# A change to a kernel

A Trainium2 kernel in Tile for eight cores. Each change is traced through the code before it is run; then its result is given, and at the end why.

## The inputs

From the reference program:

~~~python
D_MODEL = 1024
BATCH = 1
SEQ = 128
DEPTH = 1
DEC_BATCH = 1
DEC_SEQ = 256
PAST_LEN = 128
GRID_W = 64
D_MIX = D_MODEL
D_RNN = D_MIX // 2
D_FOURIER = D_MIX - D_RNN
RNN_HEADS = 8
RNN_HEAD_DIM = D_RNN // RNN_HEADS
CONV_W = 4
CONV_LEFT = 2
RG_C = 8.0
FOURIER_GROUPS = 4
FOURIER_GROUP_DIM = D_FOURIER // FOURIER_GROUPS
D_IN = 2 * D_RNN + D_FOURIER
N_GROUPS = 4
EXPERTS_PER_GROUP = 4
N_EXPERTS = N_GROUPS * EXPERTS_PER_GROUP
TOP_K = 2
D_EXPERT = D_MODEL // 2
ALPHA = (2.0 * DEPTH) ** 0.25
BETA = (8.0 * DEPTH) ** -0.25
LN_EPS = 1e-5
N_MOD = 6
kernel_name = "hybrid_rglru_fnet_hmoe_flow_step"
~~~

The reference program's inputs, by name, type and shape, before any split over the cores:

~~~text
x_prompt: bfloat16 [1, 128, 1024]
x_sample: bfloat16 [1, 256, 1024]
state_rglru: bfloat16 [1, 1, 2, 512]
c: bfloat16 [1, 1024]
c_ctx: bfloat16 [1024]
ln_in_g: bfloat16 [1024]
ln_in_b: bfloat16 [1024]
w_ada: bfloat16 [1, 1024, 6144]
b_ada: bfloat16 [1, 6144]
w_in: bfloat16 [1, 1024, 1536]
conv_w: bfloat16 [1, 4, 512]
conv_b: bfloat16 [1, 512]
rg_wa: bfloat16 [1, 2, 8, 64, 64]
rg_ba: bfloat16 [1, 2, 512]
rg_wi: bfloat16 [1, 2, 8, 64, 64]
rg_bi: bfloat16 [1, 2, 512]
rg_lam: bfloat16 [1, 2, 512]
fn_w: bfloat16 [1, 4, 128, 128]
fn_b: bfloat16 [1, 512]
w_out: bfloat16 [1, 1024, 1024]
ln1_g: bfloat16 [1, 1024]
ln1_b: bfloat16 [1, 1024]
router_g_w: bfloat16 [1, 1024, 4]
router_g_b: bfloat16 [1, 4]
router_e_w: bfloat16 [1, 1024, 16]
router_e_b: bfloat16 [1, 16]
ex_w_gate: bfloat16 [1, 16, 1024, 512]
ex_w_up: bfloat16 [1, 16, 1024, 512]
ex_w_down: bfloat16 [1, 16, 512, 1024]
ln2_g: bfloat16 [1, 1024]
ln2_b: bfloat16 [1, 1024]
~~~

## The kernel

This version passes the check below. Parts that the changes do not touch are left out, as marked.

~~~python
import numpy as np
import concourse.bass as bass
from concourse import mybir
A = mybir.AluOpType
AF = mybir.ActivationFunctionType
X = mybir.AxisListType.X
BF, F32, F16, I32, U32 = (mybir.dt.bfloat16, mybir.dt.float32, mybir.dt.float16,
                          mybir.dt.int32, mybir.dt.uint32)
GROUPS = [list(range(8))]
ALPHA = float(2.0 ** 0.25)
EPS = 1e-5
CAP = 112
def input_shard_spec():
    ax = ("core_a", "core_b", "hbm")
    return {
        "c": (None, ax), "c_ctx": (ax,), "state_rglru": (None, None, None, ax),
        "w_ada": (None, ax, None), "conv_w": (None, None, ax), "conv_b": (None, ax),
        "rg_wa": (None, None, ax, None, None), "rg_ba": (None, None, ax),
        "rg_wi": (None, None, ax, None, None), "rg_bi": (None, None, ax),
        "rg_lam": (None, None, ax),
        "fn_w": (None, ("core_a", "core_b"), None, "hbm"), "fn_b": (None, ax),
        "ex_w_gate": (None, ax, None, None), "ex_w_up": (None, ax, None, None),
        "ex_w_down": (None, ax, None, None),
    }
def _pos_embed():
    n, d = 256, 1024
    r = np.repeat(np.arange(4, dtype=np.float32), 64)
    col = np.tile(np.arange(64, dtype=np.float32), 4)
    q = d // 4
    freqs = (1.0 / (np.float32(10000.0) ** (np.arange(q, dtype=np.float32) / np.float32(q)))).astype(np.float32)
    ar, ac = r[:, None] * freqs[None], col[:, None] * freqs[None]
    return np.concatenate([np.sin(ar), np.cos(ar), np.sin(ac), np.cos(ac)], -1).astype(np.float32)
def _tables():
# ... lines 34 to 46 left out
    def dft(n):
        k = np.arange(n, dtype=np.float64)
        ang = 2 * np.pi * ((k[:, None] * k[None]) % n) / n
        return np.cos(ang) / np.sqrt(n), np.sin(ang) / np.sqrt(n)
    c1, s1 = dft(128)
    c2, s2 = dft(256)
    iota = np.tile(1 + np.arange(128)[None], (128, 1))
# ... lines 54 to 57 left out
    return ptab, sel, cst, np.concatenate([np.eye(128), np.tile(np.eye(64), (2, 2))], 1).astype(np.float16)
def kernel(tc, ins, outs):
    nc = tc.nc
    V, S, P, T, SP = nc.vector, nc.scalar, nc.gpsimd, nc.tensor, nc.sync
# ... lines 62 to 70 left out
    def after(ins_, *deps):
        for d in deps:
            tc.add_manual_dep(ins_.ins, d.name if hasattr(d, "name") else d.ins.name,
                              mybir.DependencyInfo(mybir.DependencyClass.Sync, mybir.DependencyReason.DATA),
                              reason="release")
        return ins_
    with tc.sbuf_pool(name="p", bufs=1) as pool, tc.psum_pool(name="ps", bufs=8) as pp:
        def sb(shape, dt, name, tag=None):
            return pool.tile(shape, dt, name=name, tag=tag or name)
        def ps(dt=F32, name="b"):
            return pp.tile([128, 512 if dt == F32 else 1024], dt, name=name, tag="b")
# ... lines 82 to 88 left out
        with tc.collective(replica_groups=GROUPS, sems=14,
                           shared_outs=[m1r[:], m2r[:], mixr[:], hall[:], cmb[:], y2r[:], fin[:]]) as cc:
            left = list(cc.sems)
            def exchange(out, in_, **kw):
                s = left.pop(0)
                inc = cc.remote_dma_broadcast_einops(out, in_, remote_sem=s, **kw)
                sent = cc.last_trigger
                cc.wait_inc(s, inc, acquire=[out])
                return sent
            ET = mybir.EngineType
# ... lines 99 to 102 left out
def body(nc, tc, ins, outs, sb, ps, after, exchange, off, tabs, bufs):
    V, S, P, T, SP = nc.vector, nc.scalar, nc.gpsimd, nc.tensor, nc.sync
    ptab_d, sel_d, cst_d, eye_d, ncst = tabs
    m1r, m2r, mixr, hall, cmb, y2r, fin = bufs
    def flat(t):
        return t[:].rearrange("p k q -> p (k q)")
    def bc(ap2, n):
        return ap2.unsqueeze(2).to_broadcast([ap2.shape[0], ap2.shape[1], n])
    def bk(ap2, n=8):
        return ap2.unsqueeze(1).to_broadcast([128, n, 48])
# ... lines 113 to 120 left out
    prm2 = sb([8, 128], BF, "prm2")
    prm3 = sb([25, 128], BF, "prm3")
    wi = sb([128, 8, 256], BF, "wi")
    wi_d = ins["w_in"][0].rearrange("(k p) f -> p k f", p=128)
    S.dma_start(out=cT[:, 1:2], in_=ins["c"][0].rearrange("(p f) -> p f", f=1))
    S.dma_start(out=lam[:], in_=ins["rg_lam"][0].rearrange("d (c f) -> (d c) f", f=1))
# ... lines 127 to 133 left out
    P.dma_start(out=eye2[:], in_=eye_d[:])
    def prm_load(E, t_, nm, i):
        src = ins[nm][:] if len(ins[nm].shape) == 1 else ins[nm][0]
        n = src.shape[0] // 128
        return E.dma_start(out=t_[i:i + n, :], in_=src.rearrange("(k p) -> k p", p=128))
# ... lines 139 to 142 left out
        P.dma_start(out=prm2[3:7, 64 * h:64 * h + 64], in_=ins["conv_w"][0])
# ... lines 144 to 150 left out
    SP.dma_start(out=wi[:, :, 0:64], in_=wi_d[:, :, bass.ds(spid * 64 + 512, 64)])
    eyeb = sb([128, 128], BF, "eyeb")
    onesw = sb([128, 128], BF, "onesw")
    ones16 = sb([128, 128], F16, "ones16")
# ... lines 155 to 157 left out
    wr = sb([128, 8, 24], F32, "wr")
    rb = sb([1, 24], F32, "rb")
    one1 = sb([1, 48], F32, "one1")
    io16u = sb([48, 16], U32, "io16u")
# ... lines 162 to 170 left out
    V.memset(one1[:], 1.0)
    V.memset(rb[:], -1e30)
    V.memset(wr[:], 0.0)
    V.memset(epst[:], EPS)
    def load_table(func):
        S.activation(dmy[:], dmy[:], func)
    def keep_warm(n, rhs=None):
        pw_ = ps(name="warmps")
        for _ in range(n):
            T.matmul(pw_[:, 0:512], lhsT=warm[:, 0:128], rhs=(rhs or warm)[:], start=True, stop=True)
    W = 386
    wabf = sb([128, 2, 128], BF, "wabf")
    pad = sb([128, W + 3], F16, "pad")
    mixb = sb([128, 8, 50], F16, "mixb")
    init = sb([128, 1], F32, "init")
# ... lines 186 to 190 left out
    junk = sb([128, 1024], BF, "junk")
    rstd = sb([128, 3], F32, "rstd")
    ce = sb([128, 2], F32, "ce")
    cs = sb([128, 2], F16, "cs")
# ... lines 195 to 197 left out
    xT = sb([128, 8, 384], F16, "xT")
    S.activation(ce[:], cT[:], AF.Exp, scale=-1.0)
    V.tensor_scalar(out=sp[:, 0:1], in0=lam[:], scalar1=-1.0, scalar2=None, op0=A.mult)
    V.tensor_tensor(out=sp[:, 1:2], in0=sp[:, 0:1], in1=lam[:], op=A.max)
    V.tensor_scalar(out=ce[:], in0=ce[:], scalar1=1.0, scalar2=None, op0=A.add)
    S.activation(sp[:, 2:3], sp[:, 1:2], AF.Exp, scale=-1.0)
    V.reciprocal(ce[:], ce[:])
    V.tensor_tensor(out=cs[:], in0=cT[:], in1=ce[:], op=A.mult)
    V.tensor_scalar(out=sp[:, 3:4], in0=sp[:, 2:3], scalar1=1.0, scalar2=None, op0=A.add)
# ... lines 207 to 217 left out
    m1s = sb([128, 32], F32, "m1s")
    S.activation(m1s[:], pm[:, 0:32], AF.Copy)
    S.activation(eyeb[:], eye[:], AF.Copy)
    P.memset(wabf[:], 0.0)
    P.memset(pad[:], 0.0)
    mod1_sent = exchange(m1r[:], m1s[:], repeat="R p f -> S p R f")
    def load(o_, i_):
        return after(SP.dma_start(out=o_, in_=i_), mod1_sent)
# ... lines 226 to 229 left out
    pt = ps(BF, "pt")
    prmT = sb([128, 104], F32, "prmT")
    keep_warm(2)
    tq = [ps(F16, "tq%d" % h) for h in range(2)]
    tq2 = [ps(BF, "tq2%d" % h) for h in range(2)]
    for j in range(2):
# ... lines 236 to 241 left out
        V.tensor_scalar(out=nmb[:, j:j + 1], in0=xsum[:, j, 0:1], scalar1=xsum[:, j, 1:2], scalar2=-1.0 / 32768, op0=A.add, op1=A.mult)
        S.activation(junk[:], xh[:, j], AF.Square, bias=nmb[:, j:j + 1], scale=1.0 / 32, accum_out=mv[:, j, 1:2])
        if j == 0:
            T.transpose(pt[:, 0:64], prm[:], eyeb[0:64, 0:64])
            S.activation(prmT[:, 0:64], pt[:, 0:64], AF.Copy)
            keep_warm(2)
    for k in range(8):
        T.transpose(tq2[k > 4][:, 128 * k:128 * k + 128], xs[:, 2, 128 * k:128 * k + 128], eyeb[:])
    def vec(i):
        c_ = 8 * i + (48 if i > 1 else 0)
        return prmT[:, c_:c_ + 8]
    badaT = prmT[:, 16:64]
    m1 = sb([128, 16, 2], F32, "m1")
    G1 = sb([128, 8, 2], F32, "G1")
    B1 = sb([128, 8, 2], F32, "B1")
    GB = sb([128, 8, 2, 2], F16, "GB")
    V.tensor_reduce(out=m1[:].rearrange("p b c -> p (b c)"), in_=m1r[:].rearrange("p r f -> p f r"), axis=X, op=A.add)
    V.tensor_tensor(out=m1[:], in0=m1[:], in1=bc(badaT[:, 0:16], 2), op=A.add)
    V.scalar_tensor_tensor(out=G1[:], in0=m1[:, 8:16], scalar=1.0, in1=bc(vec(0), 2), op0=A.add, op1=A.mult)
    P.tensor_scalar(out=GB[:, :, :, 0], in0=G1[:], scalar1=-1.0, scalar2=None, op0=A.mult)
    P.tensor_scalar(out=m1[:, 8:16], in0=m1[:, 8:16], scalar1=1.0, scalar2=None, op0=A.add)
    P.tensor_tensor(out=B1[:], in0=m1[:, 8:16], in1=bc(vec(1), 2), op=A.mult)
    P.tensor_tensor(out=GB[:, :, :, 1], in0=B1[:], in1=m1[:, 0:8], op=A.add)
    P.tensor_scalar(out=stc[:, 0:2, 0], in0=nmb[:], scalar1=-32.0, scalar2=None, op0=A.mult)
    T.transpose(pt[:, 96:104], prm2[:], eyeb[0:8, 0:8])
    for h in range(2):
        V.bn_stats(out=st6[:, h], in_=xs[:, 2, 512 * h:512 * h + 512])
    V.bn_aggr(out=mv[:, 2], in_=st6[:])
    def scaled(k, c_):
        t_ = slice(0, 256) if c_ else slice(256, 384)
        i_ = tq[k // 4][:, 256 * (k % 4):256 * (k % 4) + 256] if c_ else tq2[k > 4][:, 128 * k:128 * k + 128]
        if k < (4 if c_ else 5):
            S.activation(xT[:, k, t_], i_, AF.Copy, scale=G1[:, k, c_:c_ + 1])
        else:
            V.tensor_scalar(out=xT[:, k, t_], in0=i_, scalar1=G1[:, k, c_:c_ + 1], scalar2=None, op0=A.mult)
    R = sb([3, 384], F16, "R")
    rbc = sb([128, 384], F32, "rbc")
    pick = sb([3, 128], F16, "pick")
    rowc = sb([128, 2, 4], F16, "rowc")
    rows = sb([2, 2, 2, 128], F16, "rows")
    prb, pst, prt = ps(name="prb"), ps(F16, "pst"), [ps(F16, "prt%d" % h) for h in range(2)]
    prow, u1s, u1p = [ps(name="prow%d" % h) for h in range(2)], ps(name="u1s"), ps(name="u1p")
    P.tensor_copy(out=pick[:], in_=eye[0:3, 2:3].to_broadcast([3, 128]))
    keep_warm(3)
    def bias_rows(p_):
        for k in range(8):
            T.matmul(prow[p_][:, 0:4], lhsT=wi[:, k, 128 * p_:128 * p_ + 128], rhs=GB[:, k].rearrange("p c i -> p (c i)"), start=(k == 0), stop=(k == 7))
    def bias_turn(p_):
        for c_ in range(2):
            T.transpose(prt[p_][0:2, 128 * c_:128 * c_ + 128], rowc[:, p_, 2 * c_:2 * c_ + 2], eye[:])
    def u1(o_, t_, ks, first):
        for i, k in enumerate(ks):
            T.matmul(o_, lhsT=wi[:, k, 0:128], rhs=xT[:, k, t_], start=(first and i == 0), stop=False)
    bias_rows(0)
    for k in range(3):
        scaled(k, 1)
    S.activation(prmT[:, 96:104], pt[:, 96:104], AF.Copy)
    S.activation(rowc[:, 0], prow[0][:, 0:4], AF.Copy)
    S.activation(rstd[:], mv[:, :, 1], AF.Abs_reciprocal_sqrt, bias=epst[:])
    scaled(4, 1)
    V.tensor_copy(out=stc[:, 2, 0:1], in_=mv[:, 2, 0:1])
    scaled(5, 1)
    V.scalar_tensor_tensor(out=stc[:, :, 1], in0=mv[:, :, 1], scalar=EPS, in1=rstd[:], op0=A.add, op1=A.mult)
    V.tensor_copy(out=stc[:, :, 2], in_=rstd[:])
    scaled(3, 1)
    scaled(6, 1)
# ... lines 308 to 310 left out
    scaled(0, 0)
    S.activation(rows[:, 0].rearrange("p b c -> p (b c)"), prt[0][0:2, 0:256], AF.Copy)
    for k in range(1, 5):
        scaled(k, 0)
# ... lines 315 to 317 left out
    V.tensor_copy(out=R[:], in_=pst[0:3, 0:384])
    u1(u1s[:, 0:256], slice(0, 256), (2, 6, 3, 7), False)
    T.matmul(prb[:, 0:384], lhsT=pick[:], rhs=R[:], start=True, stop=True)
    for k in range(5, 8):
        scaled(k, 0)
    V.tensor_copy(out=rbc[:], in_=prb[:, 0:384])
    T.matmul(u1s[:, 0:256], lhsT=rows[:, 0, 1], rhs=R[0:2, 0:256], start=False, stop=True)
    u1(u1p[:, 0:128], slice(256, 384), (0, 5, 1, 6, 2, 7, 3, 4), True)
    T.matmul(u1p[:, 0:128], lhsT=rows[:, 0, 0], rhs=R[0:2, 256:384], start=False, stop=True)
    S.activation(rowc[:, 1], prow[1][:, 0:4], AF.Copy)
    bias_turn(1)
    load_table(AF.Exp)
    S.activation(rows[:, 1].rearrange("p b c -> p (b c)"), prt[1][0:2, 0:256], AF.Copy)
    diag = sb([128, 4, 128], F16, "diag")
    hb = sb([128, 2], F32, "hb")
    al = sb([128, 4, 8], F32, "al")
    fnw = sb([128, 64], BF, "fnw")
    cst = sb([128, ncst], F16, "cst")
    sel = sb([128, 3, 48], F16, "sel")
    wrb = sb([128, 8, 20], BF, "wrb")
    rbb = sb([1, 20], BF, "rbb")
    b2row = sb([128, 512], BF, "b2row")
    wo = sb([128, 8, 1024], BF, "wo")
    load(wa[:, 2048:4096], ins["w_ada"][0, :, 2048:4096])
    load(wa[:, 4096:6144], ins["w_ada"][0, :, 4096:6144])
    load(fnw[:], ins["fn_w"][0, 0])
    load(sel[:], sel_d[bass.ds(spid, 1)].rearrange("a p j q -> p (a j) q"))
    load(cst[:], cst_d[:])
    for i, nm in enumerate(("ln1_g", "ln1_b", "ln2_g")):
        prm_load(SP, prm3, nm, 8 * i)
    for h in range(2):
        SP.dma_start(out=prm3[24:25, 64 * h:64 * h + 64], in_=ins["fn_b"][0:1])
    for o_, i_ in ((rbb[:, 0:4], ins["router_g_b"][0:1]), (rbb[:, 4:20], ins["router_e_b"][0:1])):
        load(o_, i_)
    def load_wo(r0, dep):
        for h in range(2):
            after(SP.dma_start(out=wo[64 * h:64 * h + 64, r0:r0 + 2, :],
                               in_=ins["w_out"][0, 512 * h + 64 * r0:512 * h + 64 * r0 + 128].rearrange("(r p) d -> p r d", p=64)), dep)
    for r0 in (0, 2):
        load_wo(r0, mod1_sent)
    def C(nm):
        return cst[:, off[nm][0]:off[nm][1]]
    P.tensor_tensor(out=diag[64:128], in0=eye2[64:128, 128:256].unsqueeze(1).to_broadcast([64, 4, 128]), in1=bc(prmT[64:128, 99:103], 128), op=A.mult)
    P.tensor_scalar(out=hb[:], in0=prmT[:, 96:98], scalar1=0.5, scalar2=None, op0=A.mult)
    P.memset(mixb[:, :, 48:50], 0.0)
    eyeh = sb([128, 128], F16, "eyeh")
    P.tensor_scalar(out=eyeh[:], in0=eye[:], scalar1=0.5, scalar2=None, op0=A.mult)
    yG16 = sb([128, 8, 64], F16, "yG16")
    yo = sb([128, 8, 64], F16, "yo")
    B2h = sb([128, 8, 64], F16, "B2h")
    sq = sb([128, 8, 64], BF, "sqa")
    sqb = sb([128, 8, 64], BF, "sqb")
    for t_ in (yG16, yo, B2h, sq, sqb):
        P.memset(t_[:, :, 48:64], 0.0)
    P.memset(init[64:128], 0.0)
    P.tensor_copy(out=init[0:64], in_=prmT[0:64, 98:99])
    c0 = float(np.sqrt(2.0 / np.pi))
    gz = sb([64, W], F16, "gz")
    gt = sb([64, W], F32, "gt")
    gr = pad[0:64, 2:2 + W]
    xc = sb([128, W], F16, "xc")
    xcr = sb([128, W], F16, "xcr")
    tr, aa, th, ti, q, bt = (sb([128, W], F32, n) for n in ("tr", "aa", "th", "ti", "q", "bt"))
    ab = sb([128, 128], F16, "ab")
    xfT = sb([128, 384], F16, "xfT")
    fa = sb([128, 3, 128], F16, "fa")
    hh = sb([128, W], F16, "hh")
    m2s = sb([128, 64], F32, "m2s")
    pr, pi, u2, pm2, pab = ps(name="pr"), ps(name="pi"), ps(name="u2"), ps(name="pm2"), ps(name="pab")
    P.tensor_scalar(out=al[:, 0:2].rearrange("p a k -> p (a k)"), in0=prmT[:, 0:16], scalar1=ALPHA, scalar2=None, op0=A.mult)
    selr = sb([128, 2, 3, 48], F16, "selr")
    nr = sb([128, 3], F32, "nr")
    P.tensor_scalar(out=mv[:, 0:2, 0], in0=nmb[:], scalar1=-32.0, scalar2=None, op0=A.mult)
    P.tensor_tensor(out=nr[:], in0=mv[:, :, 0], in1=rstd[:], op=A.mult)
    P.tensor_scalar(out=nr[:], in0=nr[:], scalar1=-1.0, scalar2=None, op0=A.mult)
    P.tensor_tensor(out=selr[:, 0], in0=sel[:], in1=bc(rstd[:], 48), op=A.mult)
    P.tensor_tensor(out=selr[:, 1], in0=sel[:], in1=bc(nr[:], 48), op=A.mult)
    def gelu_arg(i, t_):
        if i == 0:
            V.tensor_tensor(out=gz[:, t_], in0=gr[:, t_], in1=gr[:, t_], op=A.mult)
        elif i == 1:
            V.tensor_scalar(out=gz[:, t_], in0=gz[:, t_], scalar1=0.044715 * c0, scalar2=c0, op0=A.mult, op1=A.add)
        else:
            V.tensor_tensor(out=gz[:, t_], in0=gz[:, t_], in1=gr[:, t_], op=A.mult)
    ts_, tp_ = slice(0, 256), slice(256, W)
    pcs, pcp = ps(name="pcs"), ps(name="pcp")
    V.tensor_tensor(out=pad[:, 2:258], in0=u1s[:, 0:256], in1=rbc[:, 0:256], op=A.mult)
    gelu_arg(0, ts_)
    gelu_arg(1, ts_)
    V.tensor_tensor(out=pad[:, 260:388], in0=u1p[:, 0:128], in1=rbc[:, 256:384], op=A.mult)
    gelu_arg(2, ts_)
    for i in range(3):
        gelu_arg(i, tp_)
    V.tensor_scalar(out=sp[:, 3:4], in0=sp[:, 3:4], scalar1=-1.0, scalar2=1e-30, op0=A.add, op1=A.add)
    V.reciprocal(sp[:, 3:4], sp[:, 3:4])
    V.tensor_scalar(out=sp[:, 4:5], in0=sp[:, 4:5], scalar1=1e-30, scalar2=sp[:, 2:3], op0=A.add, op1=A.mult)
    for pc, t_ in ((pcs, ts_), (pcp, tp_)):
        for t in range(4):
            T.matmul(pc[:, t_], lhsT=diag[64:128, t], rhs=pad[64:128, t_.start + t:t_.stop + t], start=(t == 0), stop=(t == 3))
        S.activation(xc[:, t_], pc[:, t_], AF.Identity, bias=prmT[:, 103:104])
    S.activation(gt[:], gz[:], AF.Tanh)
    def modulation2(b0, b1):
        for b in range(b0, b1):
            T.matmul(pm2[:, 2 * b - 32:2 * b - 30], lhsT=wa[:, 128 * b:128 * b + 128], rhs=cs[:], start=True, stop=True)
    modulation2(16, 26)
    keep_warm(1)
    for g, o_ in ((1, pi), (0, pr)):
        T.matmul(o_[0:64, 0:W], lhsT=wabf[0:64, g, 0:64], rhs=xc[0:64], start=True, stop=True)
        T.matmul(o_[64:128, 0:W], lhsT=wabf[64:128, g, 64:128], rhs=xc[64:128, ::-1], start=True, stop=True)
    modulation2(26, 48)
    V.tensor_scalar(out=xcr[0:64], in0=xc[0:64], scalar1=0.5, scalar2=None, op0=A.mult)
    V.tensor_tensor(out=sp[:, 4:5], in0=sp[:, 4:5], in1=sp[:, 3:4], op=A.mult)
    V.tensor_scalar(out=xcr[64:128], in0=xc[64:128, ::-1], scalar1=0.5, scalar2=None, op0=A.mult)
    V.tensor_scalar(out=sp[:, 5:6], in0=sp[:, 0:1], scalar1=0.0, scalar2=sp[:, 4:5], op0=A.max, op1=A.add)
    V.tensor_scalar(out=sp[:, 6:7], in0=sp[:, 5:6], scalar1=-4.0, scalar2=None, op0=A.mult)
    V.tensor_scalar(out=sp[:, 7:8], in0=sp[:, 5:6], scalar1=4.0, scalar2=None, op0=A.mult)
    m4sp, p4sp = sp[:, 6:7], sp[:, 7:8]
    m2_done = V.tensor_copy(out=m2s[:], in_=pm2[:, 0:64])
    mod2_sent = exchange(m2r[:], m2s[:], repeat="R p f -> S p R f")
    for r0 in (4, 6):
        load_wo(r0, m2_done)
    S.activation(ti[:], pi[:, 0:W], AF.Tanh, bias=hb[:, 1:2], scale=0.5)
    S.activation(tr[:], pr[:, 0:W], AF.Tanh, bias=hb[:, 0:1], scale=0.5)
    S.activation(aa[:], tr[:], AF.Exp, bias=m4sp, scale=m4sp)
    S.activation(th[:], tr[:], AF.Tanh, bias=p4sp, scale=p4sp)
    load_table(AF.Sqrt)
    T.matmul(pab[:, 0:64], lhsT=C("c1"), rhs=fnw[:], start=True, stop=True)
    T.matmul(pab[:, 64:128], lhsT=C("ns1"), rhs=fnw[:], start=True, stop=True)
    for c_, t0, t1 in ((1, 0, 256), (0, 256, 384)):
        for k in range(8):
            T.matmul(u2[:, t0:t1], lhsT=wi[:, k, 128:256], rhs=xT[:, k, t0:t1], start=(k == 0), stop=False)
        T.matmul(u2[:, t0:t1], lhsT=rows[:, 1, c_], rhs=R[0:2, t0:t1], start=False, stop=True)
    keep_warm(2)
    pt3 = ps(BF, "pt3")
    T.transpose(pt3[:, 0:25], prm3[:], eyeb[0:25, 0:25])
    V.scalar_tensor_tensor(out=bt[:], in0=ti[:], scalar=1.0, in1=xcr[:], op0=A.add, op1=A.mult)
    V.memset(bt[0:64, 256:258], 0.0)
    V.tensor_copy(out=bt[64:128, 128:130], in_=prmT[64:128, 98:99].to_broadcast([64, 2]))
    V.tensor_copy(out=ab[:], in_=pab[:, 0:128])
    V.tensor_tensor(out=q[:], in0=aa[:], in1=aa[:], op=A.mult)
    V.memset(aa[0:64, 256:258], 0.0)
    V.memset(aa[64:128, 128:130], 0.0)
    V.tensor_copy(out=xfT[:], in_=u2[:, 0:384])
    V.scalar_tensor_tensor(out=q[:], in0=q[:], scalar=1.0, in1=th[:], op0=A.add, op1=A.mult)
    V.memset(q[64:128, 128:130], 1.0)
    S.activation(q[:], q[:], AF.Sqrt)
    pf, py, ph, po = ps(name="pf"), ps(name="py"), ps(name="ph"), ps(name="po")
    for j in range(3):
        T.matmul(pf[:, 128 * j:128 * j + 128], lhsT=xfT[:, 128 * j:128 * j + 128], rhs=ab[:], start=True, stop=True)
    V.tensor_copy(out=prmT[:, 64:89], in_=pt3[:, 0:25])
    V.tensor_tensor(out=fa[:], in0=pf[:, 0:384].rearrange("p (j f) -> p j f", j=3), in1=bc(rstd[:], 128), op=A.mult)
    V.tensor_tensor(out=bt[:], in0=bt[:], in1=q[:], op=A.mult)
    m2 = sb([128, 4, 8, 2], F32, "m2")
    G2 = sb([128, 8, 2], F32, "G2")
    B2 = sb([128, 8, 2], F32, "B2")
    ma = sb([128, 7, 64], F32, "ma")
    P.tensor_tensor(out=ma[:, 0:4], in0=m2r[:, 0:4], in1=m2r[:, 4:8], op=A.add)
    P.tensor_tensor(out=ma[:, 4:6], in0=ma[:, 0:2], in1=ma[:, 2:4], op=A.add)
    P.tensor_tensor(out=ma[:, 6], in0=ma[:, 4], in1=ma[:, 5], op=A.add)
    P.tensor_tensor(out=m2[:].rearrange("p m k c -> p (m k) c"), in0=ma[:, 6].rearrange("p (b c) -> p b c", c=2), in1=bc(badaT[:, 16:48], 2), op=A.add)
    def expand(E, src_, d):
        E.tensor_copy(out=d[:, :, 0:32], in_=src_[:, :, 1:2].to_broadcast([128, 8, 32]))
        E.tensor_copy(out=d[:, :, 32:48], in_=src_[:, :, 0:1].to_broadcast([128, 8, 16]))
    g1e, G2e, B2e = (sb([128, 8, 48], F32, n_) for n_ in ("g1e", "G2e", "B2e"))
    P.tensor_scalar(out=al[:, 2:4].rearrange("p a k -> p (a k)"), in0=prmT[:, 64:80], scalar1=ALPHA, scalar2=None, op0=A.mult)
    expand(P, m2[:, 0], g1e)
    P.tensor_copy(out=rb[:, 0:4], in_=rbb[:, 0:4])
    P.tensor_copy(out=rb[:, 8:24], in_=rbb[:, 4:20])
    P.tensor_scalar(out=m2[:, 2], in0=m2[:, 2], scalar1=1.0, scalar2=None, op0=A.add)
    P.tensor_tensor(out=G2[:], in0=m2[:, 2], in1=bc(vec(2), 2), op=A.mult)
    P.tensor_tensor(out=B2[:], in0=m2[:, 2], in1=bc(vec(3), 2), op=A.mult)
    P.tensor_tensor(out=B2[:], in0=B2[:], in1=m2[:, 1], op=A.add)
    expand(P, G2[:], G2e)
    expand(P, B2[:], B2h)
    V.tensor_tensor_scan(hh[:], aa[:], bt[:], init[:], A.mult, A.add)
    gate_done = V.scalar_tensor_tensor(out=gt[:], in0=gt[:], scalar=1.0, in1=gr, op0=A.add, op1=A.mult)
    def residual_in(k0, k1):
        for k in range(k0, k1):
            for j in range(3):
                lhs = (xh[:, j] if j < 2 else xs[:, 2])[:, 128 * k:128 * k + 128]
                T.matmul(po[:, 48 * k:48 * k + 48], lhsT=lhs, rhs=selr[:, 0, j], start=(j == 0), stop=False)
                T.matmul(po[:, 48 * k:48 * k + 48], lhsT=onesf[:], rhs=selr[:, 1, j], start=False, stop=(j == 2))
    residual_in(0, 4)
    for j in range(2):
        T.matmul(py[64:128, 0:256], lhsT=fa[:, j, 0:64], rhs=C("c2")[:, 256 * j:256 * j + 256], start=(j == 0), stop=False)
        T.matmul(py[64:128, 0:256], lhsT=fa[:, j, 64:128], rhs=C("s2")[:, 256 * j:256 * j + 256], start=False, stop=(j == 1))
    T.matmul(py[64:128, 256:384], lhsT=fa[:, 2, 0:64], rhs=C("c1"), start=True, stop=False)
    T.matmul(py[64:128, 256:384], lhsT=fa[:, 2, 64:128], rhs=C("s1"), start=False, stop=True)
    for j in range(3):
        S.activation(mixb[64:128, :, 16 * j:16 * j + 16], py[64:128, 128 * j:128 * j + 128].rearrange("c (s q) -> c s q", q=16),
                     AF.Identity, bias=prmT[64:128, 88:89])
    for p_, t_ in ((slice(0, 64), 385), (slice(64, 128), 127)):
        S.activation(mixb[p_, :, 48:49], hh[p_, t_:t_ + 1].unsqueeze(1).to_broadcast([64, 8, 1]), AF.Copy)
    load_table(AF.Abs_reciprocal_sqrt)
    residual_in(4, 8)
    T.matmul(ph[0:64, 0:W], lhsT=eyeh[:, 0:64], rhs=hh[:], start=True, stop=False)
    T.matmul(ph[0:64, 0:W], lhsT=eyeh[:, 64:128], rhs=hh[:, ::-1], start=False, stop=True)
    V.tensor_tensor(out=mixb[0:64, :, 0:32].rearrange("c s (j q) -> c j s q", q=16), in0=ph[0:64, 0:256].rearrange("c (j s q) -> c j s q", j=2, q=16),
                    in1=gt[:, 0:256].rearrange("c (j s q) -> c j s q", j=2, q=16), op=A.mult)
    V.tensor_tensor(out=mixb[0:64, :, 32:48], in0=ph[0:64, 258:386].rearrange("c (s q) -> c s q", q=16),
                    in1=gt[:, 258:386].rearrange("c (s q) -> c s q", q=16), op=A.mult)
    mix_sent = exchange(mixr[:], mixb[:], rearrange="R p S f -> S p R f")
    xr1 = sb([128, 8, 48], F32, "xr1")
    V.tensor_tensor(out=xr1[:], in0=po[:, 0:384].rearrange("p (k q) -> p k q", q=48), in1=bc(al[:, 0], 48), op=A.mult)
    V.tensor_tensor(out=xr1[:], in0=xr1[:], in1=bc(al[:, 1], 48), op=A.add)
    wg = sb([128, 2, 8, 512], BF, "wg")
    wu = sb([128, 2, 8, 512], BF, "wu")
    def bulk(e, which, h, *deps):
        if which == "d":
            d = SP.dma_start(out=wd[:, e, 2 * h:2 * h + 2], in_=ins["ex_w_down"][0, e].rearrange("(k p) f -> p k f", p=128)[:, 2 * h:2 * h + 2])
        else:
            t_, nm = (wg, "ex_w_gate") if which == "g" else (wu, "ex_w_up")
            d = SP.dma_start(out=t_[:, e, 4 * h:4 * h + 4], in_=ins[nm][0, e].rearrange("(k p) f -> p k f", p=128)[:, 4 * h:4 * h + 4])
        return after(d, *deps)
    po_out = [ps(name="po_out%d" % h) for h in range(2)]
    y1 = sb([128, 8, 48], F32, "y1")
    y16 = sb([128, 8, 48], F16, "y16a")
    HALF = (slice(0, 4), slice(4, 8))
    for o_, i_ in ((wrb[:, :, 0:4], ins["router_g_w"][0].rearrange("(k p) e -> p k e", p=128)),
                   (wrb[:, :, 4:20], ins["router_e_w"][0].rearrange("(k p) e -> p k e", p=128))):
        after(SP.dma_start(out=o_, in_=i_), gate_done)
    for w_ in ("g", "u"):
        for h in range(2):
            bulk(0, w_, h, gate_done)
    pmu, pl0, ptb = ps(name="pmu"), ps(name="pl0"), ps(F16, "ptb")
    keep_warm(5)
    for k in range(8):
        T.transpose(ptb[64 * (k // 4):64 * (k // 4) + 64, 128 * (k % 4):128 * (k % 4) + 128], B2h[:, k], eye[:])
    expand(P, B2[:], B2e)
    P.tensor_scalar(out=io16u[:], in0=C("iota")[0:48, 0:16], scalar1=-1.0, scalar2=None, op0=A.add)
    P.tensor_copy(out=wr[:, :, 0:4], in_=wrb[:, :, 0:4])
    P.tensor_copy(out=wr[:, :, 8:24], in_=wrb[:, :, 4:20])
    for h, hs in enumerate(HALF):
        for m in range(4 * h, 4 * h + 4):
            for r in range(8):
                T.matmul(po_out[h][:, 48 * (m % 4):48 * (m % 4) + 48], lhsT=wo[:, r, 128 * m:128 * m + 128], rhs=mixr[:, r, 0:48], start=(r == 0), stop=(r == 7))
        V.tensor_tensor(out=y1[:, hs], in0=po_out[h][:, 0:192].rearrange("p (k q) -> p k q", q=48), in1=g1e[:, hs], op=A.mult)
        V.tensor_tensor(out=y16[:, hs], in0=y1[:, hs], in1=xr1[:, hs], op=A.add)
    for E, hs in zip((P, V), HALF):
        E.tensor_tensor(out=y1[:, hs], in0=y1[:, hs], in1=xr1[:, hs], op=A.add)
    B2t = sb([128, 512], F16, "B2t")
    L0 = sb([48, 24], F32, "L0")
    def token_root(sq_, r_):
        pvt = ps(name="pvt")
        for h in range(2):
            for k in range(8):
                T.matmul(pvt[64 * h:64 * h + 64, 0:1], lhsT=sq_[:, k], rhs=onesw[:, 0:1], start=(k == 0), stop=(k == 7))
        S.activation(r_[:], pvt[:, 0:1], AF.Abs_reciprocal_sqrt, bias=epst[:])
    yG = sb([128, 8, 48], F32, "yG")
    r1t = sb([128, 1], F32, "r1t")
    r1 = sb([128, 48], F32, "r1")
    for k in range(4):
        T.matmul(pmu[:, 0:48], lhsT=ones16[:], rhs=y16[:, k], start=(k == 0), stop=False)
    for k in range(4, 8):
        T.matmul(pmu[:, 0:48], lhsT=ones16[:], rhs=y16[:, k], start=False, stop=(k == 7))
    S.activation(B2t[:], ptb[:, 0:512], AF.Copy)
    T.matmul(pl0[0:48, 0:24], lhsT=one1[:], rhs=rb[:], start=True, stop=False)
    for k in range(8):
        T.matmul(pl0[0:48, 0:24], lhsT=B2e[:, k], rhs=wr[:, k], start=False, stop=(k == 7))
    for hs in HALF:
        V.tensor_tensor(out=y1[:, hs], in0=y1[:, hs], in1=bk(pmu[:, 0:48], 4), op=A.subtract)
        S.activation(sq[:, hs, 0:48], y1[:, hs], AF.Square)
    for hs in HALF:
        V.tensor_tensor(out=yG[:, hs], in0=y1[:, hs], in1=G2e[:, hs], op=A.mult)
        S.activation(yG16[:, hs, 0:48], yG[:, hs], AF.Copy)
    token_root(sq, r1t)
    S.activation(L0[:], pl0[0:48, 0:24], AF.Copy)
    pl = ps(name="pl")
    for k in range(4):
        T.matmul(pl[0:48, 0:24], lhsT=yG[:, k], rhs=wr[:, k], start=(k == 0), stop=False)
    for k in range(4, 8):
        T.matmul(pl[0:48, 0:24], lhsT=yG[:, k], rhs=wr[:, k], start=False, stop=(k == 7))
    htk = sb([128, 512], BF, "htk")
    LL = sb([48, 24], F32, "LL")
    ptk = ps(F16, "ptk")
    for k in range(8):
        T.transpose(ptk[64 * (k // 4):64 * (k // 4) + 64, 128 * (k % 4):128 * (k % 4) + 128], yG16[:, k], eye[:])
    dr1 = sb([48, 48], F16, "dr1")
    pv = ps(name="pv")
    P.tensor_scalar(out=dr1[:], in0=eye[0:48, 0:48], scalar1=r1t[0:48], scalar2=None, op0=A.mult)
    T.matmul(pv[:, 0:48], lhsT=onesf[0:48], rhs=dr1[:], start=True, stop=True)
    load_table(AF.Exp)
    S.activation(r1[:], pv[:, 0:48], AF.Copy)
    V.scalar_tensor_tensor(out=LL[:], in0=pl[0:48, 0:24], scalar=r1t[0:48], in1=L0[:], op0=A.mult, op1=A.add)
    V.scalar_tensor_tensor(out=htk[:], in0=ptk[:, 0:512], scalar=r1t[:], in1=B2t[:], op0=A.mult, op1=A.add)
    for h in range(2):
        exchange(hall[:, :, 512 * h:512 * h + 512], htk[64 * h:64 * h + 48], repeat="R (j p) f -> S (R p) j f", sizes=dict(j=3, p=16))
    keep_warm(11)
    y2x = sb([128, 8, 384], BF, "y2x", "xh")
    P.memset(y2x[:].rearrange("p m t -> p (m t)"), 0.0)
    gm, em = sb([48, 8], F32, "gm"), sb([48, 8], F32, "em")
    gi, ei = sb([48, 8], U32, "gi"), sb([48, 8], U32, "ei")
    rt = sb([48, 8], F32, "rt")
    out_g = sb([48, 4], F32, "out_g")
    EL = sb([48, 4, 4], F32, "EL")
    ex4 = sb([48, 4], F32, "ex4")
    eo = sb([48, 2, 16], F32, "eo")
    comb = sb([48, 16], F32, "comb")
    GL, LE, EF = LL[:, 0:8], LL[:, 8:24], EL[:].rearrange("t g j -> t (g j)")
    V.max(gm[:], GL)
    V.max_index(gi[:], gm[:], GL)
    V.tensor_scalar(out=rt[:, 0:1], in0=gm[:, 0:1], scalar1=-1.0, scalar2=None, op0=A.mult)
    V.tensor_tensor(out=out_g[:], in0=io16u[:, 0:4], in1=gi[:, 0:1].to_broadcast([48, 4]), op=A.not_equal)
    S.activation(ex4[:], GL[:, 0:4], AF.Exp, bias=rt[:, 0:1], accum_out=rt[:, 1:2])
    V.scalar_tensor_tensor(out=EL[:], in0=out_g[:].unsqueeze(2).to_broadcast([48, 4, 4]), scalar=-1e30, in1=LE.rearrange("t (g j) -> t g j", g=4), op0=A.mult, op1=A.add)
    V.max(em[:], EF)
    V.tensor_tensor(out=rt[:, 3:4], in0=em[:, 1:2], in1=em[:, 0:1], op=A.subtract)
    S.activation(rt[:, 4:5], rt[:, 3:4], AF.Exp)
    V.max_index(ei[:], em[:], EF)
    for i in range(2):
        V.tensor_tensor(out=eo[:, i], in0=io16u[:], in1=ei[:, i:i + 1].to_broadcast([48, 16]), op=A.is_equal)
    V.tensor_scalar(out=rt[:, 5:6], in0=rt[:, 4:5], scalar1=1.0, scalar2=rt[:, 1:2], op0=A.add, op1=A.mult)
    V.scalar_tensor_tensor(out=eo[:, 0], in0=eo[:, 1], scalar=rt[:, 4:5], in1=eo[:, 0], op0=A.mult, op1=A.add)
    V.reciprocal(rt[:, 6:7], rt[:, 5:6])
    comb_done = V.tensor_scalar(out=comb[:], in0=eo[:, 0], scalar1=rt[:, 6:7], scalar2=None, op0=A.mult)
    exchange(cmb[:], comb[:], rearrange="R (j p) (S e) -> S (R p) j e", sizes=dict(j=3, p=16))
    pz = ps(F16, "pz")
    stt = sb([128, 8], F16, "stt")
    V.tensor_copy(out=stt[:], in_=mixr[:, :, 48])
    T.transpose(pz[0:8, 0:128], stt[:], eye[:])
    wd = sb([128, 2, 4, 1024], BF, "wd", "wo")
    selk = sb([128, 3, 2], BF, "selk")
    V.tensor_scalar(out=selk[:], in0=cmb[:], scalar1=0.0, scalar2=None, op0=A.is_gt)
    bulk(0, "d", 0, comb_done)
    bulk(0, "d", 1, comb_done)
    for w_ in ("g", "u", "d"):
        for h in range(2):
            bulk(1, w_, h, comb_done)
    for h in range(2):
        load(b2row[64 * h:64 * h + 64], ins["ln2_b"][0, 512 * h:512 * h + 512].partition_broadcast(64))
    pk, pn = ps(name="pk"), ps(name="pn")
    for j in range(3):
        for jj in range(j):
            T.matmul(pk[:, 2 * j:2 * j + 2], lhsT=onesb[:], rhs=selk[:, jj], start=(jj == 0), stop=False)
        T.matmul(pk[:, 2 * j:2 * j + 2], lhsT=C("tri"), rhs=selk[:, j], start=(j == 0), stop=True)
    for j in range(3):
        T.matmul(pn[:, 0:2], lhsT=onesb[:], rhs=selk[:, j], start=(j == 0), stop=(j == 2))
    pos = sb([128, 3, 2], F32, "pos")
    V.tensor_tensor(out=pos[:], in0=pk[:, 0:6].rearrange("p (j e) -> p j e", e=2), in1=selk[:], op=A.mult)
    cnti = sb([1, 2], I32, "cnti")
    def one_hot(cp, sfx, scaled, E=V):
        nm_ = ("ow" if scaled else "oh") + sfx
        t_ = [sb([128, 2, CAP], BF, nm_ + str(j), None if sfx else (("q", "bt", "aa") if scaled else ("tr", "th", "ti"))[j]) for j in range(3)]
        for j in range(3):
            for e in range(2):
                kw = dict(scalar2=cmb[:, j, e:e + 1], op1=A.mult) if scaled else dict(scalar2=None)
                E.tensor_scalar(out=t_[j][:, e], in0=C("iota")[:, 0:CAP], scalar1=cp[:, j, e:e + 1], op0=A.is_equal, **kw)
        return t_
    def gather_tokens(oh):
        xg = sb([128, 8, 2, CAP], BF, "xg", "xs")
        px = [ps(name="px%d" % k) for k in range(8)]
        def gather(k, j):
            T.matmul(px[k][:, 0:2 * CAP], lhsT=hall[:, j, 128 * k:128 * k + 128], rhs=oh[j][:].rearrange("p e s -> p (e s)"), start=(j == 0), stop=(j == 2))
        for k in range(4):
            gather(k, 0)
        for k in range(8):
            for j in range(1 if k < 4 else 0, 3):
                gather(k, j)
# ... lines 676 to 678 left out
            else:
                S.activation(o_, px[k][:, 0:2 * CAP], AF.Copy)
        return xg
    def down(ye, hid, e, h):
        pd = ps(name="pd")
        for f in range(4):
            T.matmul(pd[0:CAP, :], lhsT=hid[:, f], rhs=wd[:, e, f, 512 * h:512 * h + 512], start=(f == 0), stop=(f == 3))
        if h:
            S.activation(ye[:, e, 512:1024], pd[0:CAP, :], AF.Copy)
        else:
            V.tensor_copy(out=ye[:, e, 0:512], in_=pd[0:CAP, :])
    def experts(xg, ow, sink):
        owT = sb([CAP, 2, 384], BF, "owT")
        ye = sb([CAP, 2, 1024], BF, "ye", "wi")
        for e in range(2):
            hid = sb([128, 4, CAP], BF, "hid%d" % e)
            for f in range(4):
# ... lines 696 to 700 left out
                tg = sb([128, 2, CAP], F32, "tg%d%d" % (e, f), "tg%d" % (f % 2))
                S.activation(tg[:, 0], pg[:, 0:CAP], AF.Tanh, scale=0.5)
                V.scalar_tensor_tensor(out=tg[:, 1], in0=tg[:, 0], scalar=1.0, in1=pg[:, 0:CAP], op0=A.add, op1=A.mult)
                V.scalar_tensor_tensor(out=hid[:, f], in0=tg[:, 1], scalar=0.5, in1=pu[:, 0:CAP], op0=A.mult, op1=A.mult)
            pw = ps(BF, "pw")
            for j in range(3):
                T.transpose(pw[0:CAP, 128 * j:128 * j + 128], ow[j][:, e], eyeb[:])
            V.tensor_copy(out=owT[:, e].rearrange("p (s j q) -> p j s q", s=8, j=3), in_=pw[0:CAP, 0:384].rearrange("p (j s q) -> p j s q", j=3, s=8))
            if e == 0:
# ... lines 710 to 712 left out
        def back(m, e):
            if e == 0:
                p2.append(ps(name="p2"))
            T.matmul(p2[m][:, 0:384], lhsT=ye[:, e, 128 * m:128 * m + 128], rhs=owT[:, e], start=(e == 0), stop=(e == 1))
            if e:
                sink(m, p2[m])
# ... lines 719 to 729 left out
    def overflow_chunk(cp):
# ... lines 731 to 733 left out
        for k in range(8):
            px = ps(name="px")
            for j in range(3):
                T.matmul(px[:, 0:2 * CAP], lhsT=hall[:, j, 128 * k:128 * k + 128], rhs=ohx[j][:].rearrange("p e s -> p (e s)"), start=(j == 0), stop=(j == 2))
            S.activation(xg[:, k].rearrange("p e s -> p (e s)"), px[:, 0:2 * CAP], AF.Copy)
        owT = sb([CAP, 2, 384], BF, "owTx")
        ye = sb([CAP, 2, 1024], BF, "yex")
# ... lines 741 to 743 left out
        for e in range(2):
            pg, pu = ps(name="pg"), ps(name="pu")
            for o_, w_ in ((pg, wg), (pu, wu)):
                for k in range(8):
                    T.matmul(o_[0:CAP, :], lhsT=xg[:, k, e], rhs=w_[:, e, k], start=(k == 0), stop=(k == 7))
            S.activation(tgx[:, 0], pg[0:CAP, :], AF.Tanh, scale=0.5)
            S.activation(tgx[:, 2], pg[0:CAP, :], AF.Copy)
            S.activation(tgx[:, 3], pu[0:CAP, :], AF.Copy)
            V.scalar_tensor_tensor(out=tgx[:, 1], in0=tgx[:, 0], scalar=1.0, in1=tgx[:, 2], op0=A.add, op1=A.mult)
            V.scalar_tensor_tensor(out=hidt[:], in0=tgx[:, 1], scalar=0.5, in1=tgx[:, 3], op0=A.mult, op1=A.mult)
            ph_ = ps(BF, "phx")
            for f in range(4):
                T.transpose(ph_[:, CAP * f:CAP * f + CAP], hidt[:, 128 * f:128 * f + 128], eyeb[0:CAP, 0:CAP])
            S.activation(hid[:].rearrange("p f s -> p (f s)"), ph_[:, 0:4 * CAP], AF.Copy)
            pw = ps(BF, "pw")
            for j in range(3):
                T.transpose(pw[0:CAP, 128 * j:128 * j + 128], owx[j][:, e], eyeb[:])
            for j in range(3):
                S.activation(owT[:, e].rearrange("p (s j q) -> p j s q", s=8, j=3)[:, j], pw[0:CAP, 128 * j:128 * j + 128].rearrange("p (s q) -> p s q", s=8), AF.Copy)
            for h in range(2):
                pd = ps(name="pd")
                for f in range(4):
                    T.matmul(pd[0:CAP, :], lhsT=hid[:, f], rhs=wd[:, e, f, 512 * h:512 * h + 512], start=(f == 0), stop=(f == 3))
                S.activation(ye[:, e, 512 * h:512 * h + 512], pd[0:CAP, :], AF.Copy)
        for m in range(8):
            p2 = ps(name="p2")
# ... lines 770 to 773 left out
            for t_, g_ in ((slice(0, 32), 1), (slice(32, 48), 0)):
                S.activation(yt[:, :, t_], i_[:, :, t_], AF.Copy, scale=m2[:, 3, m, g_:g_ + 1])
            V.tensor_tensor(out=x_, in0=x_, in1=yt[:], op=A.add)
    oh = one_hot(pos, "", False)
    V.tensor_reduce(out=cnti[:, 0:1], in_=pn[0:1, 0:2], axis=X, op=A.max)
    sto = sb([8, 128], BF, "sto")
    V.tensor_copy(out=sto[:], in_=pz[0:8, 0:128])
# ... lines 781 to 785 left out
        V.tensor_copy(out=cp[:], in_=pos[:])
# ... lines 787 to 790 left out
    def send(m, p2):
        def part(m_):
            return y2s[:, m_ // 2, :, m_ % 2, :], y2x[:, m_].rearrange("p (s q) -> p s q", s=8)
        def add(E, m_):
            o_, x_ = part(m_)
            E.tensor_tensor(out=o_, in0=o_, in1=x_, op=A.add)
        def pair(h):
            exchange(y2r[:, h].rearrange("p r m q -> p r (m q)"), y2s[:, h].rearrange("p r m q -> p r (m q)"), rearrange="R p S f -> S p R f")
# ... lines 799 to 803 left out
        for t_, g_ in ((slice(0, 32), 1), (slice(32, 48), 0)):
            if m in (1, 3, 5, 6):
                S.activation(o[:, :, t_], i[:, :, t_], AF.Copy, scale=m2[:, 3, m, g_:g_ + 1])
            else:
                V.scalar_tensor_tensor(out=o[:, :, t_], in0=i[:, :, t_], scalar=m2[:, 3, m, g_:g_ + 1], in1=x[:, :, t_], op0=A.mult, op1=A.add)
# ... lines 809 to 820 left out
    P.tensor_tensor(out=xr2[:], in0=y1[:], in1=bk(r1[:]), op=A.mult)
    P.tensor_tensor(out=xr2[:], in0=xr2[:], in1=bc(al[:, 2], 48), op=A.mult)
    P.tensor_tensor(out=xr2h[:], in0=xr2[:], in1=bc(al[:, 3], 48), op=A.add)
    experts(xg, ow, send)
    load_table(AF.Abs_reciprocal_sqrt)
# ... lines 826 to 831 left out
    def to_mean(rhs, ones, **kw):
        T.matmul(pmu2[:, 0:48], lhsT=ones[:], rhs=rhs, **kw)
    for k in (6, 7):
        to_mean(xr2h[:, k], ones16, start=(k == 6), stop=False)
    def parts_sum(h):
        o_ = pq[max(h - 1, 0)][:, 96 * (h == 1):96 * (h == 1) + 96]
        T.matmul(o_, lhsT=eye[:], rhs=xf_[:, 96 * h:96 * h + 96], start=True, stop=False)
        for r in range(8):
            T.matmul(o_, lhsT=eyeb[:], rhs=y2r[:, h, r].rearrange("p m q -> p (m q)"), start=False, stop=(r == 7))
    groups = ((0, slice(0, 4)), (1, slice(4, 6)), (2, slice(6, 8)))
    def cols(g):
        return pq[g][:, 0:96 if g else 192].rearrange("p (k q) -> p k q", q=48)
# ... lines 844 to 846 left out
    V.tensor_copy(out=yb[:, 0:4], in_=cols(0))
    parts_sum(2)
    V.tensor_copy(out=yb[:, 4:6], in_=cols(1))
# ... lines 850 to 855 left out
    keep_warm(3)
    S.activation(mu2[:], pmu2[:, 0:48], AF.Copy)
    for g, hs in groups:
        V.tensor_tensor(out=yc[:, hs], in0=cols(g), in1=bk(mu2[:], hs.stop - hs.start), op=A.subtract)
        if g != 1:
            S.activation(sqb[:, hs if g == 0 else HALF[1], 0:48], yc[:, hs if g == 0 else HALF[1]], AF.Square)
    for hs in HALF:
        V.tensor_tensor(out=yo[:, hs, 0:48], in0=yc[:, hs], in1=bc(vec(4)[:, hs], 48), op=A.mult)
    pot = ps(F16, "pot")
    for k in range(4):
        T.transpose(pot[0:64, 128 * k:128 * k + 128], yo[:, k], eye[:])
    token_root(sqb, r2t)
    for k in range(4):
        T.transpose(pot[64:128, 128 * k:128 * k + 128], yo[:, 4 + k], eye[:])
# ... lines 870 to 872 left out
        V.scalar_tensor_tensor(out=otk[:, cs_], in0=pot[:, cs_], scalar=r2t[:], in1=b2row[:, cs_], op0=A.mult, op1=A.add)
# ... lines 874 to 879 left out
~~~

## The check

Each version is built for the chip and then run in the instruction-level simulator with its race detector on. The run must end, and the outputs must be finite and agree with the reference within bounds. A version can fail by a data race, a semaphore race, a deadlock, NaN or inf, wrong values, a read of memory that it has not written, or a refusal by the build. The simulator fills memory that was never written with NaN and refuses most reads of bytes that still belong to an earlier tile. Tile gives a tile its slot at its first write; tiles of one tag take their slots in the order in which the code first writes them, while other ready work may be reordered; a deadlock over slots is found when the kernel is built. The race detector takes semaphore waits and drains, with what follows from them, as order. Queue order serves between TensorE's matmuls and transposes, except in the row-tile case below; on another engine it does not order a compute instruction's write after an earlier compute instruction's read, whatever the distance. It also counts as data races, when nothing orders them, two engines on one PSUM bank and 32-partition quadrant, reads included; two matmuls from different row tiles of one tiling mode into one bank and quadrant; and two Pool instructions in which different Q7 cores both read or both write the same 16 partitions, the cores being counted from each operand's start partition. A wait on an engine's compute instruction covers its earlier compute instructions. Most reads of SBUF or PSUM bytes last written under another tensor's name are refused, padding included.

## Change 1, to the kernel above

~~~diff
--- before.py
+++ after.py
@@ -402,9 +402,9 @@
     ts_, tp_ = slice(0, 256), slice(256, W)
     pcs, pcp = ps(name="pcs"), ps(name="pcp")
     V.tensor_tensor(out=pad[:, 2:258], in0=u1s[:, 0:256], in1=rbc[:, 0:256], op=A.mult)
+    V.tensor_tensor(out=pad[:, 260:388], in0=u1p[:, 0:128], in1=rbc[:, 256:384], op=A.mult)
     gelu_arg(0, ts_)
     gelu_arg(1, ts_)
-    V.tensor_tensor(out=pad[:, 260:388], in0=u1p[:, 0:128], in1=rbc[:, 256:384], op=A.mult)
     gelu_arg(2, ts_)
     for i in range(3):
         gelu_arg(i, tp_)
@@ -443,34 +443,38 @@
     load_table(AF.Sqrt)
     T.matmul(pab[:, 0:64], lhsT=C("c1"), rhs=fnw[:], start=True, stop=True)
     T.matmul(pab[:, 64:128], lhsT=C("ns1"), rhs=fnw[:], start=True, stop=True)
+    pt3 = ps(BF, "pt3")
+    T.transpose(pt3[:, 0:25], prm3[:], eyeb[0:25, 0:25])
     for c_, t0, t1 in ((1, 0, 256), (0, 256, 384)):
         for k in range(8):
             T.matmul(u2[:, t0:t1], lhsT=wi[:, k, 128:256], rhs=xT[:, k, t0:t1], start=(k == 0), stop=False)
         T.matmul(u2[:, t0:t1], lhsT=rows[:, 1, c_], rhs=R[0:2, t0:t1], start=False, stop=True)
     keep_warm(2)
-    pt3 = ps(BF, "pt3")
-    T.transpose(pt3[:, 0:25], prm3[:], eyeb[0:25, 0:25])
     V.scalar_tensor_tensor(out=bt[:], in0=ti[:], scalar=1.0, in1=xcr[:], op0=A.add, op1=A.mult)
     V.memset(bt[0:64, 256:258], 0.0)
     V.tensor_copy(out=bt[64:128, 128:130], in_=prmT[64:128, 98:99].to_broadcast([64, 2]))
+    V.tensor_copy(out=prmT[:, 64:89], in_=pt3[:, 0:25])
     V.tensor_copy(out=ab[:], in_=pab[:, 0:128])
     V.tensor_tensor(out=q[:], in0=aa[:], in1=aa[:], op=A.mult)
     V.memset(aa[0:64, 256:258], 0.0)
     V.memset(aa[64:128, 128:130], 0.0)
-    V.tensor_copy(out=xfT[:], in_=u2[:, 0:384])
     V.scalar_tensor_tensor(out=q[:], in0=q[:], scalar=1.0, in1=th[:], op0=A.add, op1=A.mult)
     V.memset(q[64:128, 128:130], 1.0)
+    V.tensor_copy(out=xfT[:], in_=u2[:, 0:384])
     S.activation(q[:], q[:], AF.Sqrt)
     pf, py, ph, po = ps(name="pf"), ps(name="py"), ps(name="ph"), ps(name="po")
     for j in range(3):
         T.matmul(pf[:, 128 * j:128 * j + 128], lhsT=xfT[:, 128 * j:128 * j + 128], rhs=ab[:], start=True, stop=True)
-    V.tensor_copy(out=prmT[:, 64:89], in_=pt3[:, 0:25])
-    V.tensor_tensor(out=fa[:], in0=pf[:, 0:384].rearrange("p (j f) -> p j f", j=3), in1=bc(rstd[:], 128), op=A.mult)
+    for j in range(3):
+        S.activation(fa[:, j], pf[:, 128 * j:128 * j + 128], AF.Copy, scale=rstd[:, j:j + 1])
     V.tensor_tensor(out=bt[:], in0=bt[:], in1=q[:], op=A.mult)
     m2 = sb([128, 4, 8, 2], F32, "m2")
     G2 = sb([128, 8, 2], F32, "G2")
     B2 = sb([128, 8, 2], F32, "B2")
     ma = sb([128, 7, 64], F32, "ma")
+    P.tensor_copy(out=rb[:, 0:4], in_=rbb[:, 0:4])
+    P.tensor_copy(out=rb[:, 8:24], in_=rbb[:, 4:20])
+    P.tensor_scalar(out=al[:, 2:4].rearrange("p a k -> p (a k)"), in0=prmT[:, 64:80], scalar1=ALPHA, scalar2=None, op0=A.mult)
     P.tensor_tensor(out=ma[:, 0:4], in0=m2r[:, 0:4], in1=m2r[:, 4:8], op=A.add)
     P.tensor_tensor(out=ma[:, 4:6], in0=ma[:, 0:2], in1=ma[:, 2:4], op=A.add)
     P.tensor_tensor(out=ma[:, 6], in0=ma[:, 4], in1=ma[:, 5], op=A.add)
@@ -479,16 +483,11 @@
         E.tensor_copy(out=d[:, :, 0:32], in_=src_[:, :, 1:2].to_broadcast([128, 8, 32]))
         E.tensor_copy(out=d[:, :, 32:48], in_=src_[:, :, 0:1].to_broadcast([128, 8, 16]))
     g1e, G2e, B2e = (sb([128, 8, 48], F32, n_) for n_ in ("g1e", "G2e", "B2e"))
-    P.tensor_scalar(out=al[:, 2:4].rearrange("p a k -> p (a k)"), in0=prmT[:, 64:80], scalar1=ALPHA, scalar2=None, op0=A.mult)
     expand(P, m2[:, 0], g1e)
-    P.tensor_copy(out=rb[:, 0:4], in_=rbb[:, 0:4])
-    P.tensor_copy(out=rb[:, 8:24], in_=rbb[:, 4:20])
     P.tensor_scalar(out=m2[:, 2], in0=m2[:, 2], scalar1=1.0, scalar2=None, op0=A.add)
     P.tensor_tensor(out=G2[:], in0=m2[:, 2], in1=bc(vec(2), 2), op=A.mult)
     P.tensor_tensor(out=B2[:], in0=m2[:, 2], in1=bc(vec(3), 2), op=A.mult)
     P.tensor_tensor(out=B2[:], in0=B2[:], in1=m2[:, 1], op=A.add)
-    expand(P, G2[:], G2e)
-    expand(P, B2[:], B2h)
     V.tensor_tensor_scan(hh[:], aa[:], bt[:], init[:], A.mult, A.add)
     gate_done = V.scalar_tensor_tensor(out=gt[:], in0=gt[:], scalar=1.0, in1=gr, op0=A.add, op1=A.mult)
     def residual_in(k0, k1):
@@ -543,6 +542,8 @@
     keep_warm(5)
     for k in range(8):
         T.transpose(ptb[64 * (k // 4):64 * (k // 4) + 64, 128 * (k % 4):128 * (k % 4) + 128], B2h[:, k], eye[:])
+    expand(P, B2[:], B2h)
+    expand(P, G2[:], G2e)
     expand(P, B2[:], B2e)
     P.tensor_scalar(out=io16u[:], in0=C("iota")[0:48, 0:16], scalar1=-1.0, scalar2=None, op0=A.add)
     P.tensor_copy(out=wr[:, :, 0:4], in_=wrb[:, :, 0:4])
@@ -580,11 +581,11 @@
     for hs in HALF:
         V.tensor_tensor(out=yG[:, hs], in0=y1[:, hs], in1=G2e[:, hs], op=A.mult)
         S.activation(yG16[:, hs, 0:48], yG[:, hs], AF.Copy)
-    token_root(sq, r1t)
-    S.activation(L0[:], pl0[0:48, 0:24], AF.Copy)
     pl = ps(name="pl")
     for k in range(4):
         T.matmul(pl[0:48, 0:24], lhsT=yG[:, k], rhs=wr[:, k], start=(k == 0), stop=False)
+    token_root(sq, r1t)
+    S.activation(L0[:], pl0[0:48, 0:24], AF.Copy)
     for k in range(4, 8):
         T.matmul(pl[0:48, 0:24], lhsT=yG[:, k], rhs=wr[:, k], start=False, stop=(k == 7))
     htk = sb([128, 512], BF, "htk")
~~~

### Trace

1. Hunks in order.
 - The multiply writing `pad[:, 260:388]` from `u1p` moves ahead of `gelu_arg(0, ts_)`.
 - `pt3` and its transpose move ahead of the `u2` loops (tag "b", 8 bufs).
 - The copy into `prmT[:, 64:89]` moves up on VectorE; the `xfT` copy moves below the `q` memset.
 - `fa` changes from one VectorE multiply to three ScalarE copies with `scale=rstd[:, j:j+1]`.
 - The Pool writes of `rb` and `al[:, 2:4]` move before `ma`.
 - `expand(P, G2[:], G2e)` and `expand(P, B2[:], B2h)` move from before the scan to after the `ptb` transposes of `B2h`.
 - `pl` and its first four matmuls move ahead of `token_root(sq, r1t)`.

2. First hunk. `pad[:, 260:388]` is disjoint from columns 2:258; `gelu_arg(0, ts_)` reads `gr` columns 0:256, thus pad 2:258. The tail readers still follow. Closed.

3. `pt3` order on tag "b". Previously first writes ran pr/pi, u2, pm2, pab, pt3; now pab, pt3, u2. Earlier first-write order: u1s, u1p, pcs, pcp, pm2, warmps, pi, pr, pab. With eight slots, it is enough for pt3 that the tiles eight and more allocations back are released. The tiles before pt3 are pcs, pcp, pm2, warmps, pi, pr, pab (seven), and the eighth back is prow or u1-era, whose readers all come earlier in the code. Then u2 can take a slot freed by pcs, read by the `xc` activation, also earlier. No reader of an old tile depends on the newcomer. `prm3` is loaded by SP before; eyeb 25×25 is unchanged. Closed.

4. The `prmT[:, 64:89]` copy: is any reader of those columns now before its writer? `al[:, 2:4]` reads 64:80 and stands after the copy. `vec(2)` gives 64:72, `vec(3)` 72:80, `vec(4)` 80:88; bias uses 88:89. `vec(0)`, `vec(1)` give 0:16; `badaT` 16:64. All reads follow. `rb` was memset to -1e30 on VectorE before; `rbb` is loaded before the new place. Closed.

5. `fa` on ScalarE: output fa[:, j] is F16 [128,128] in SBUF; `pf` F32 PSUM; scale a [128,1] F32 pointer, legal since the Trainium skill's ScalarE page allows per-partition scale. `rstd` is [128,3], so j=2 is in range. The reads of pf and matmul writes share a bank, but Tile serialises them; j=0 waits or not, tile tracking is by bank. Copy after `load_table(AF.Sqrt)` and the Sqrt: the same skill's table-set page says copy appears in every set. Values equal pf·rstd as before. Closed.

6. Moved `xfT`: its first reader is the `pf` matmul, later. `q` writes are independent. Closed.

7. The moved expands. `B2h` is `sb([128, 8, 64], F16)`; before, `P.memset(t_[:, :, 48:64], 0.0)` covers only columns 48:64. `expand(P, B2[:], B2h)` writes 0:32 and 32:48. The transposes `T.transpose(ptb[...], B2h[:, k], eye[:])` read all 64 columns. Is there another write of columns 0:48 ahead of these transposes? The printed lines show only the memset in the loop `for t_ in (yG16, yo, B2h, sq, sqb)`, and B2h is created just above it; the lines between there and the transposes are printed without gaps. So for k=0 the transpose reads columns 0:48 that nothing has written; likewise k=4 and k=7.

8. Could Tile order the read behind the later expand? Dependencies are traced from program order: the expand is a later write, so it gets a write-after-read edge to the transposes, not the reverse. The transpose therefore always runs first, and never with filled columns.

9. How it shows: B2h has a tag of its own name, so its slot may be fresh bytes, filled with NaN by the simulator. Either the never-written read is refused at once, or NaN spreads through `ptb`. The path onward is `B2t` by `S.activation(B2t[:], ptb[:, 0:512], AF.Copy)`, then `htk`, then `hall`, then the expert inputs. The read precedes any such output; the transpose itself meets the unwritten bytes.

10. G2e: first reader `yG` on VectorE comes after the new place, as does `B2e`. Closed.

11. `pl` before `token_root`: the pl matmuls need `yG[:, 0:4]` and `wr`, both written above. First-write order becomes pl, then `pvt`; pl remains open across the `pvt` group, but they are separate tiles, hence separate banks, so first_mm in pvt does not clear pl's bits. Old readers of their slots come earlier. Closed.

12. Weighing: only the B2h move fails, on every schedule. The simulator fills unwritten memory with NaN, so the choice lies between a refused read and NaN found on the way. The columns were never written, and the direct cause is a read before any write; NaN as the reported symptom is the near alternative. The forecast is the read of unwritten memory.

Verdict before the run: it reads memory that it has not written, or goes out of bounds (chance of passing: 2 in 100).

### Result

The version produced NaN or inf.

~~~text
concourse.bass_interp.WorkerFailure: Worker process crashed during simulation: 1 (exit code 1), 2 (exit code 1), 3 (exit code 1), 4 (exit code 1), 5 (exit code 1), 6 (exit code 1), 7 (exit code 1), 8 (exit code 1)
Worker 1 raised bass_rust.NonfiniteError: ptb_694 has 49152 nan elements, 75%
(The other workers' errors are in this exception's `raised`, and on stderr.)
~~~

## Trying a fix

Step 7 found it: `B2h` columns 0:48 reach the `ptb` transposes unwritten. The 49152 NaN in `ptb_694` are 2 × 48 partitions × 512 columns, 75% of the 128 × 512 region. The moved `expand(P, B2[:], B2h)` must precede those transposes; the `G2e` and `B2e` expands already precede their readers.

~~~diff
--- before.py
+++ after.py
@@ -541,7 +541,7 @@
     pmu, pl0, ptb = ps(name="pmu"), ps(name="pl0"), ps(F16, "ptb")
     keep_warm(5)
+    expand(P, B2[:], B2h)
     for k in range(8):
         T.transpose(ptb[64 * (k // 4):64 * (k // 4) + 64, 128 * (k % 4):128 * (k % 4) + 128], B2h[:, k], eye[:])
-    expand(P, B2[:], B2h)
     expand(P, G2[:], G2e)
     expand(P, B2[:], B2e)
~~~

The expand writes columns 0:48 and the earlier memset 48:64, so every transpose reads written bytes and Tile makes it wait for Pool. The late place and the other moves stay. No tile is added and no first write of tag "b" changes order. The remaining risk is a second fault hidden behind the NaN, in the reordered `pl` and `token_root` or later; their slots and readers appear sound. Chance of passing: 93 in 100.

The patched version passed the check.

The pass confirms the cause and clears the try's doubt about a second fault hidden behind the NaN, for the simulator; the patched version was not run on a chip. The patch cures the fault and adds no order beyond the read's need. It gives up only the placing of the `B2h` expand behind the transposes; the old place before the scan would also serve. The other hunks ran together, so none is proven alone.

## Why change 1 failed

Tile takes dependencies in code order, so a fill that stands after a read becomes a later write and never supplies that read. The original kernel was protected because its `B2h` expand, placed ahead of the scan, stood before the transposes.

A chip would be harmed too: whatever the SBUF held would go through `B2t` into `htk` rows 0:48 and 64:112, which are exchanged as token data (not run).

The trace in hindsight. The trace foresaw the failure but not its symptom: a refused read was forecast and the run reported NaN. Step 7 decided it, by asking what writes columns 0:48 of `B2h`.

Step 12, "The forecast is the read of unwritten memory", did not hold: the read was let through and NaN was found in `ptb`. The check's statement that unwritten memory is filled with NaN pointed there, and step 9 had left both open.

Step 3, "the eighth back is prow or u1-era", does not settle the tile: it is `prt[1]`, first written by `bias_turn(1)`. Its reader, the `rows[:, 1]` activation, is also earlier, so the closure holds. The step's list "u1s, u1p, pcs" leaves out `prt[0]`, `prow[1]`, `pst` and `prb`, between `u1s` and `u1p`, and `prt[1]`, between `u1p` and `pcs`. The old order in that step, "pr/pi, u2, pm2, pab, pt3", is false: `modulation2(16, 26)` first writes `pm2` before `pi` and `pr`, and `u2` and then the `warmps` of `keep_warm(2)` come between `pab` and `pt3`.

The patched version keeps the other hunks and passes, which settles their doubts for the simulator when they stand together.

To carry over. When a fill is moved later in a Tile kernel, check that it still stands in code before every read that needs the bytes it fills; a memset of padding columns does not cover the live ones, and here the simulator reported it as NaN in the tile that the transposes wrote.
